# A change to a kernel

A Trainium2 kernel in raw Bass. Each change is traced through the code before it is run; then its result is given, and at the end why.

## The inputs

From the reference program:

~~~python
D_MODEL = 1024
BATCH = 1
SEQ = 256
DEPTH = 2
CHUNK = 64
N_MEM = 256
D_MIX = D_MODEL
D_GLA = D_MIX // 2
D_SGU = D_MIX - D_GLA
GLA_HEADS = 4
D_QK = D_GLA // 2
GLA_DK = D_QK // GLA_HEADS
GLA_DV = D_GLA // GLA_HEADS
GATE_RANK = 16
GATE_TEMP = 16.0
SGU_GROUPS = 4
SGU_BLOCK = 128
SGU_CH = D_SGU // SGU_GROUPS
XATTN_HEADS = 4
XATTN_DH = D_MODEL // XATTN_HEADS
N_EXPERTS = 16
N_EXPERT_GROUPS = 4
EXPERTS_PER_GROUP = N_EXPERTS // N_EXPERT_GROUPS
TOP_K = 2
D_EXPERT = D_MODEL // 2
DN_ALPHA = (2.0 * DEPTH) ** 0.25
DN_BETA = (8.0 * DEPTH) ** -0.25
LN_EPS = 1e-5
RMS_EPS = 1e-6
D_IN = 2 * D_QK + 2 * D_GLA + GATE_RANK + 2 * D_SGU
DEPTH_2 = 1
F32 = jnp.float32
EPS = 1e-6
PLE_DIM = 256
A_HEADS = 8
A_HEAD_DIM = 64
A_WIDTH = A_HEADS * A_HEAD_DIM
MOBA_BLOCK = 256
MOBA_TOPK = 3
MOBA_QCHUNK = 16
SSD_D_INNER = D_MODEL
SSD_HEAD_DIM = 64
SSD_HEADS = SSD_D_INNER // SSD_HEAD_DIM
SSD_GROUPS = 2
SSD_D_STATE = 128
SSD_CONV = 4
SSD_CHUNK = 256
MOE_GROUPS = 4
OFF_Q = 0
def setup_inputs(seed=0):
    out = dict(first_inputs(seed))
    for name, value in second_inputs(seed + 1).items():
        if name != "x":
            out[name + "_2"] = value
    return out
def setup_inputs(seed=0):
    import zlib
    import numpy as np
    out = dict(_drawn_inputs(seed))
    spreads = {}
    factors = {'d_skip_2': 5.133,
     'ssd_norm_g_2': 3.056,
     'ffn_norm_g_2': 2.682,
     'b_rg_2': 4.382,
     'b_re_2': 8.0,
     'final_norm_g_2': 2.857}
    for name, (base, spread) in spreads.items():
        noise = np.random.default_rng([zlib.crc32(name.encode()), seed]).standard_normal(out[name].shape)
        drawn = base * np.exp(spread * noise) if base else spread * noise
        out[name] = jnp.asarray(drawn.astype(out[name].dtype))
    for name, factor in factors.items():
        out[name] = (out[name] * factor).astype(out[name].dtype)
    return out
~~~

## The kernel

This version passes the check below. Parts that the changes do not touch are left out, as marked.

~~~python
from contextlib import ExitStack
import concourse.bass as bass
from concourse import mybir
F32 = mybir.dt.float32
F32R = mybir.dt.float32r
ACT = mybir.ActivationFunctionType
ALU = mybir.AluOpType
AX = mybir.AxisListType.X
P = 128
CHUNK_COLS = 2048
RAW = 4
UNIT = 1024
# ... lines 13 to 15 left out
class Counter:
    def __init__(self, eng, sem):
        self.eng, self.sem, self.n = eng, sem, 0
    def link(self, ins):
        self.n += 1
        ins.then_inc(self.sem, 1)
        self.eng.wait_ge(self.sem, self.n)
def build(nc, a, out):
    DEPTH, D = a["w_in"].shape[0], a["w_in"].shape[1]
    T = a["x"].shape[1]
    TT = T // P
    KC = D // P
    NE, FF = a["w_gate"].shape[1], a["w_gate"].shape[3]
    FC = FF // P
    DQK = a["w_a2"].shape[2]
    DGLA = a["gla_norm_g"].shape[1]
    RANK = a["w_a2"].shape[1]
    DSGU = a["sgu_ln_g"].shape[1]
    GH = 4
    DK, DV = DQK // GH, DGLA // GH
    LCH = 64
    SG = a["w_s"].shape[1]
# ... lines 38 to 43 left out
    SH = a["a_log_2"].shape[1]
    SP = D // SH
    SGR = 2
    CONV = a["conv_w_2"].shape[1]
    CDIM = a["conv_w_2"].shape[2]
    CB = CDIM // P
    XB_BLOCKS = CDIM // 512
    PLE = a["p_2"].shape[3]
# ... lines 52 to 72 left out
    moe_at = []
# ... lines 74 to 95 left out
    UNITS = 12
# ... lines 97 to 100 left out
        next_slot = H_SLOT
        plan_job(L + "routerT", L + "router")
        next_slot = H_SLOT
        plan_job(L + "pos")
    def gate_at(e):
        return UNITS * e - 4 if e else 0
    def down_at(e):
        return UNITS * e + 16 if e < NE - 1 else UNITS * e + 8
    def plan_moe(gate, up, down):
        nonlocal n_units, plain, next_slot
        moe_at.append((n_units, list(turns)))
        def halves(w):
            c = w.shape[0] // P // 2
            return [w.rearrange("(c p) n -> p c n", p=P)[:, c * j:c * j + c, :] for j in range(2)]
        for e in range(NE + 1):
            if e < NE:
                stream.extend(halves(gate[e]) + halves(up[e]))
            if e:
                stream.extend(halves(down[e - 1]))
        for _ in range(UNITS * NE):
            plain_before[n_units] = plain
            plain += 1
            n_units += 1
        next_slot = 0
    for l in range(DEPTH):
        L = f"{l}."
        plan_job(L + "xT0", L + "xT1")
        w = a["w_in"][l]
        for name, c0, small in (("qk", O_Q, ("aT", "z")), ("v", O_V, ("memT0", "memT1", "wsT", "decay", "qT")),
                                ("vs", O_VS, ("kv0", "kv1")), ("u", O_U, ("mix_sgu", "o0", "o1")), ("r", O_R, ())):
            plan_dense([cols(w, c0, j) for j in range(2)], L + name)
            if l == 0 and name == "vs":
                plan_job("colc")
            plan_job(*[L + s for s in small])
        plan_dense([cols(a["wk_x"][l], 0, j) for j in range(2)], L + "k0a", L + "k0b")
        plan_job(L + "yT0", L + "yT1")
        plan_dense([rows(a["w_out"][l], j) for j in range(4)], L + "h0", L + "h1")
        plan_dense([cols(a["wk_x"][l], 512, j) for j in range(2)], L + "k1a", L + "k1b")
        plan_dense([cols(a["wv_x"][l], 0, j) for j in range(2)], L + "xva")
        plan_job(L + "x1T0", L + "x1T1")
        for b in range(2):
            plan_dense([cols(a["wq_x"][l], 512 * b, j) for j in range(2)], L + f"q{b}a", L + f"q{b}b")
        plan_dense([cols(a["wv_x"][l], 512, j) for j in range(2)], L + "xvb")
        plan_job(L + "s0", L + "s1", L + "pT0", L + "pT1", L + "oT0", L + "oT1")
        plan_dense([rows(a["wo_x"][l], j) for j in range(4)], L + "xh0", L + "xh1")
        plan_routing(L, "x2T")
        plan_moe(a["w_gate"][l], a["w_up"][l], a["w_down"][l])
    w = a["w_in_2"][0]
    plan_job("2.xT0", "2.xT1")
    HB = 4
    columns = {"q": O_Q2, "k": O_K2, "v": O_V2} | {f"xb{b}": O_XB2 + 512 * b for b in range(XB_BLOCKS)}
    columns |= {f"{g}{b}": c0 + 512 * b for g, c0 in (("z", O_Z2), ("ga", O_GA2), ("gb", O_GB2)) for b in range(2)}
    between = {"q": ("dtT", "dt"), "v": ("s0",), "xb0": ("pT0", "s1"), "xb1": ("oT0", "pT1", "s2"), "xb2": ("oT1", "pT2", "s3"),
               "z0": ("oT2", "pT3", "cs"), "z1": ("oT3", "csT", "cb", "xs0", "xs1"), "ga0": ("csb0",), "ga1": ("y0", "csb1"),
               "gb0": ("y1", "csb2"), "gb1": ("y2", "csb3")}
    for name, c0 in columns.items():
        jobs = ("a", "b") if name[0] in "qkx" else ("",)
        plan_dense([cols(w, c0, j) for j in range(2)], *[f"2.{name}{ab}" for ab in jobs])
        plan_job(*[f"2.{small}" for small in between.get(name, ())])
    plan_dense([rows(a["w_out_a_2"][0], j) for j in range(2)], "2.ya0", "2.ya1")
    plan_job("2.y3")
    plan_job("2.uT0", "2.uT1")
    plan_dense([rows(a["w_out_b_2"][0], j) for j in range(4)], "2.yb0", "2.yb1")
    plan_job("2.mT0", "2.mT1")
    plan_dense([rows(a["w_out_2"][0], j) for j in range(4)], "2.h0", "2.h1")
    plan_routing("2.", "x1T")
    plan_moe(a["w_gate_2"][0], a["w_up_2"][0], a["w_down_2"][0])
    plan_job("2.pT")
    plan_dense([a["w_ple_proj_2"][0].rearrange("(c p) n -> p c n", p=P)], "2.pp0", "2.pp1")
# ... lines 170 to 175 stand in the diff
        def sem(name):
            return ctx.enter_context(nc.semaphore(name))
        raw = sb("raw", [P, RAW, CHUNK_COLS])
        w_high = sb("w_high", [P, SPLIT, UNIT], F32R)
        w_low = sb("w_low", [P, SPLIT, UNIT], F32R)
        act_high = sb("act_high", [P, KC, T], F32R)
        act_low = sb("act_low", [P, KC, T], F32R)
        aux_high = sb("aux_high", [P, KC, T], F32R)
        aux_low = sb("aux_low", [P, KC, T], F32R)
        x = sb("x_res", [P, TT, D])
        W1, W2, W3 = (sb(f"work{i}", [P, 2048]) for i in range(1, 4))
        with ExitStack() as dense_only:
            GA, GB = (dense_only.enter_context(nc.sbuf_tensor(f"gate_{k}", [P, 2048], F32)) for k in "ab")
            XB = dense_only.enter_context(nc.sbuf_tensor("xbc", [P, CB * T], F32))
            W0 = dense_only.enter_context(nc.sbuf_tensor("work0", [P, 2048], F32))
        x_odd = sb("x_odd", [P, KC, QUAD, 2, OWN], F32R)
        out_high, out_low = sb("out_high", [P, D], F32R), sb("out_low", [P, D], F32R)
        turner = sb("turner", [P, 3 * P + 4 * NE], F32R)
        unused = sb("unused", [P, CB * T - 2 * D - 3 * P - 4 * NE])
        picked = [sb(f"picked_{k}", [P, TT, QUAD, 2, OWN], F32R) for k in ("even", "odd")]
        norm_p = sb("norm_params", [P, 2, D])
        ident = sb("ident", [P, P])
        tri = sb("tri", [P, TT, T])
        dist = sb("dist", [P, P + T])
        later = sb("later", [P, P])
        half = sb("half", [P, 2])
        NARROW = DEPTH * RANK + 2 * NE + SH + 4
        nar_high = sb("nar_high", [P, KC, NARROW], F32R)
        nar_low = sb("nar_low", [P, KC, NARROW], F32R)
        colc = sb("colc", [P, (CONV + 1) * CB + DEPTH * SG])
        bias = sb("bias", [P, 16 + 20 + 3 * SH])
        st = sb("stats", [P, 812])
        hT = sb("hT", [P, FC, P], F32R)
        spread = sb("spread", [P, 2, 2 * P + 2 * NE], F32R)
# ... lines 210 to 216 stand in the diff
        x_loaded = [sem(f"x_loaded{t}") for t in range(TT)]
        names = """ident_ready small_loaded narrow_loaded norm_loaded rank_loaded mixp_loaded mem_loaded rows_loaded p_loaded
            consts_ready narrow_high narrow_ready act_chain dve_chain pool_chain turned_high normed
            soft_ready kdec_ready osq_ready vnorm_ready ymix_ready
            smax_ready exp_ready p_ready router_max router_exp moe_added
            conv_done xbc_ready dt_soft dt_ready e_ready m_ready u_ready usq_ready m2_ready
            arg_ready arg_exp stored picks_ready routed tok_high tok_low residual_ready""".split()
        S = {n: sem(n) for n in names}
        (picks_made, gates_high, turner_ready, x_filled, x_packed, gu_copied, hidden_filled, silu_done, hidden_done,
         hidden_high, hidden_low, slots_filled, spread_copied, gates_copied, y_high_done, y_low_done, sums_done, sum_copied,
         gate_silu, hid_ready, hid_turned, hid_high, hid_low, y_added) = (
            [sem(f"{n}{m}") for m in range(DEPTH + 1)] for n in
            """picks_made gates_high turner_ready x_filled x_packed gu_copied hidden_filled silu_done hidden_done
            hidden_high hidden_low slots_filled spread_copied gates_copied y_high_done y_low_done sums_done sum_copied
            gate_silu hid_ready hid_turned hid_high hid_low y_added""".split())
        def slot_ps(name):
            s = job[name][0]
            return ps[:, 2 * s:2 * s + 2, :].rearrange("p b n -> p (b n)")
        def slot_banks(name):
            s = job[name][0]
            return ps[:, 2 * s:2 * s + 2, :]
        def wait_full(eng, name):
            slot, turn = job[name]
            eng.wait_ge(filled[slot], turn + 1)
        def wait_released(eng, name):
            slot, turn = job[name]
            eng.wait_ge(free[slot], turn + 1)
        def frees(ins, name):
            ins.then_inc(free[job[name][0]], 1)
        def wait_unit_used(eng, n):
            if n in last_of_job:
                wait_full(eng, last_of_job[n])
            else:
                eng.wait_ge(unit_used, plain_before[n] + 1)
        def gate_used(m, e):
            return moe_at[m][0] + gate_at(e) + 3
        def up_used(m, e):
# ... lines 254 to 261 stand in the diff
        N_R = DEPTH * RANK
        N_DT = N_R + NE
        N_RE = N_DT + SH
        nar_raw = W3[:, 0:KC * NARROW].rearrange("p (c n) -> p c n", c=KC)
        b_router = bias[:, 0:16]
        b_re = bias[:, 16:36]
        dt_bias = bias[:, 36:36 + SH]
        neg_a = bias[:, 36 + SH:36 + 2 * SH]
        d_skip = bias[:, 36 + 2 * SH:36 + 3 * SH]
        rows_raw = GA[0:colc.shape[1], 1888:1888 + P]
        conv_w = [colc[:, k * CB:(k + 1) * CB] for k in range(CONV)]
        conv_b = colc[:, CONV * CB:(CONV + 1) * CB]
        b_s = [colc[:, (CONV + 1) * CB + l * SG:(CONV + 1) * CB + (l + 1) * SG] for l in range(DEPTH)]
        qk = W0[:, 0:1024].rearrange("p (t n) -> p t n", t=TT)
        v_gla = W0[:, 1024:2048].rearrange("p (t n) -> p t n", t=TT)
        silu_r = W1[:, 0:1024].rearrange("p (t n) -> p t n", t=TT)
        gelu_u = W1[:, 1024:2048].rearrange("p (t n) -> p t n", t=TT)
        gelu_v = W2[:, 0:1024].rearrange("p (t n) -> p t n", t=TT)
        log_a = W2[:, 1024:1536].rearrange("p (t n) -> p t n", t=TT)
        k_dec = W2[:, 1536:2048].rearrange("p (t n) -> p t n", t=TT)
        ymix = W3[:].rearrange("p (t n) -> p t n", t=TT)
        state = GA[:, 0:1024].rearrange("p (a c n) -> p a c n", a=PAIRS, c=NCH)
        soft = GA[:, 1024:1536].rearrange("p (t n) -> p t n", t=TT)
        aT = GA[0:RANK + 1, 1600:1600 + T]
        qT_gla = GB[:, 0:512].rearrange("p (a t) -> p a t", a=PAIRS)
        wsT = GB[:, 512:1024].rearrange("p (g t) -> p g t", g=SG)
        ws_raw = GB[:, 1024:1536].rearrange("p (g t) -> p g t", g=SG)
        osq = GB[:, 1024:2048].rearrange("p (t b n) -> p t b n", t=TT, b=2)
        gn_g, sln_g, sln_b = (XB[:, 512 * i:512 * i + 512] for i in range(3))
        w_a2 = XB[0:RANK + 1, 1536:1536 + DQK]
        summed = GA[:].rearrange("p (t n) -> p t n", t=TT)
        mem_tok = W1[:].rearrange("p (t n) -> p t n", t=TT)
        narT = W2[0:NE + 4, 1792:1792 + T]
        kT = W1[:].rearrange("p (f m) -> p f m", f=KC)
        xv = W2[:].rearrange("p (t n) -> p t n", t=TT)
        qT = W0[:].rearrange("p (f t) -> p f t", f=KC)
        prob = W3[:].rearrange("p (t h m) -> p t h m", t=TT, h=XH)
        pT = GA[:].rearrange("p (h b t) -> p h b t", h=XH, b=TT)
        silu_g = W0[:, 0:1024].rearrange("p (t n) -> p t n", t=TT)
        hid = W0[:, 1024:2048].rearrange("p (t n) -> p t n", t=TT)
        y_acc = W1[:].rearrange("p (t n) -> p t n", t=TT)
        gu_own = W2[:, 0:2 * FF]
        siluT, hidT = W2[:, 2 * FF:2 * FF + FC * OWN], W2[:, 2 * FF + FC * OWN:2 * FF + 2 * FC * OWN]
        twice = W2[:, 2 * FF + 2 * FC * OWN:2 * FF + 2 * FC * OWN + OWN]
        x_even = [v[:].rearrange("p c t -> p (c t)").rearrange("p (c e h s) -> p c e h s", c=KC // 2, e=QUAD, h=2) for v in (act_high, act_low)]
        def own_rows(e, c):
            e4 = e % QUAD
            if e // QUAD % 2:
                return x_odd[:, c, e4, :, :].rearrange("p h s -> p (h s)")
            return x_even[c // (KC // 2)][:, c % (KC // 2), e4, :, :].rearrange("p h s -> p (h s)")
        def own_group(q, g):
            if q % 2:
                return x_odd[:, 2 * g:2 * g + 2, :, :, :]
            c = 2 * g % (KC // 2)
            return x_even[2 * g // (KC // 2)][:, c:c + 2, :, :, :]
        x_tok = [v[:].rearrange("p c t -> p (c t)").rearrange("p (t n) -> p t n", t=TT) for v in (aux_high, aux_low)]
        gates = st[:, 512:512 + TT * NE].rearrange("p (t n) -> p t n", t=TT)
        def stat(at, *shape):
            n = 1
            for k in shape:
                n *= k
            flat = st[:, at:at + n]
            if len(shape) == 1:
                return flat
            dims = " ".join("abcd"[:len(shape)])
            return flat.rearrange(f"p ({dims}) -> p {dims}", **dict(zip("abcd", shape)))
        bn, mean_var, rstd = stat(0, TT, 2, 6), stat(24, TT, 2), stat(28, TT, 1)
        chunk_decay = stat(32, PAIRS, NCH)
        o_ms, o_rs = stat(40, TT, GH), stat(48, TT, GH)
        v_bn, v_mv, v_rstd = stat(64, TT, SG, 6), stat(112, TT, SG, 2), stat(128, TT, SG, 1)
        neg_max, p_sum, p_inv = stat(136, TT, XH), stat(144, TT, XH), stat(152, TT, XH)
        logits = stat(160, TT, NE + 4)
        rank, beat, top = stat(200, TT, 4, 4), stat(232, TT, 4, 4), stat(264, TT, 4, 4)
        r_max, r_sum, r_inv = stat(296, TT, 1), stat(298, TT, 1), stat(300, TT, 1)
        g_score, g_max, g_eq = stat(304, TT, 4), stat(312, TT, 1), stat(316, TT, 4)
        g_seen, g_first = stat(324, TT, 4), stat(332, TT, 4)
        probs = stat(340, TT, NE)
        g_prob, e_max, e_pick, m_sel = stat(372, TT, 4), stat(380, TT, 4), stat(388, TT, 4), stat(396, TT, 1)
        dt_in, dt_soft, dt = stat(400, TT, SH), stat(432, TT, SH), stat(464, TT, SH)
        da, cs = stat(544, TT, SH), stat(576, TT, SH)
        neg_max2, p_sum2, p_inv2 = stat(608, TT, 2), stat(612, TT, 2), stat(616, TT, 2)
        u_ms, u_rs = stat(620, TT, SGR), stat(624, TT, SGR)
        pick, at_place, slot_at = stat(672, TT, NE), stat(704, TT, NE), stat(768, TT, NE)
        slot_gate, most = stat(806, 2), stat(810, 1)
        crowded = stat(811, 1).bitcast(mybir.dt.int32)
        h_tok = W0[:].rearrange("p (t n) -> p t n", t=TT)
        q2T = W1[:, 0:1024].rearrange("p (f t) -> p f t", f=4)
        k2T = W1[:, 1024:2048].rearrange("p (f t) -> p f t", f=4)
        v2 = W2[:, 0:1024].rearrange("p (t n) -> p t n", t=TT)
        p2 = [W0[:, 1024 * k:1024 * k + 768].rearrange("p (h n) -> p h n", h=2) for k in range(2)]
        p2T = W2[:, 1024:1792].rearrange("p (h n) -> p h n", h=2)
        zs = W3[:].rearrange("p (t n) -> p t n", t=TT)
        PADW = T + CONV - 1
        pad = [(GA, GB)[k][:, 0:4 * PADW].rearrange("p (b t) -> p b t", b=4) for k in range(2)]
        xbcT = XB[:].rearrange("p (b t) -> p b t", b=CB)
        ga = GA[:].rearrange("p (t n) -> p t n", t=TT)
        gb = GB[:].rearrange("p (t n) -> p t n", t=TT)
        xs = W0[:].rearrange("p (t n) -> p t n", t=TT)
        xdt = W1[:].rearrange("p (t n) -> p t n", t=TT)
# ... lines 361 to 367 stand in the diff
            return vec.rearrange("(a n) -> a n", a=1).to_broadcast([P, n])
        norms = [(a["ln_g"][l, k], a["ln_b"][l, k]) for l in range(DEPTH) for k in range(3)]
        norms += [(a[k][0] if k != "final_norm_g_2" else a[k], None)
                  for k in ("mix_norm_g_2", "ssd_norm_g_2", "ffn_norm_g_2", "final_norm_g_2")]
        norm_need = []
        for g, b in norms:
            norm_need.append((norm_need[-1] if norm_need else 0) + (16 if b is None else 32))
        block = ctx.enter_context(nc.Block())
        @block.sync
        def _(sp):
# ... lines 378 to 387 stand in the diff
            sp.wait_ge(S["stored"], 16 * TT)
        @block.gpsimd
        def _(pool):
            chain = Counter(pool, S["pool_chain"])
            chain.link(nc.gpsimd.memset(ident[:], 0.0))
            nc.gpsimd.affine_select(ident[:], ident[:], [[-1, P]], ALU.not_equal, 1.0, base=0, channel_multiplier=1).then_inc(S["ident_ready"], 1)
            chain.link(nc.gpsimd.memset(tri[:], 1.0))
            for t in range(TT):
                chain.link(nc.gpsimd.affine_select(tri[:, t, :], tri[:, t, :], [[1, T]], ALU.is_ge, 0.0, base=-P * t, channel_multiplier=-1))
            for t in range(TT):
                at = dist[:, 0:P] if t == 0 else dist[:, P:P + T]
                chain.link(nc.gpsimd.iota(at, [[1, P * (t + 1)]], base=-P * t, channel_multiplier=-1, allow_small_or_imprecise_dtypes=True))
                chain.link(nc.gpsimd.affine_select(at, at, [[-1, P * (t + 1)]], ALU.is_ge, NEG, base=P * t, channel_multiplier=1))
            chain.link(nc.gpsimd.memset(later[:], 1.0))
            chain.link(nc.gpsimd.affine_select(later[:], later[:], [[-1, P]], ALU.is_gt, 0.0, base=0, channel_multiplier=1))
            chain.link(nc.gpsimd.memset(later[LCH:P, 0:LCH], 0.0))
            chain.link(nc.gpsimd.memset(half[:], 0.0))
            chain.link(nc.gpsimd.memset(half[0:LCH, 0:1], 1.0))
            chain.link(nc.gpsimd.memset(half[LCH:P, 1:2], 1.0))
            chain.link(nc.gpsimd.iota(slot_no[:], [[1, OWN]], base=0, channel_multiplier=0, allow_small_or_imprecise_dtypes=True))
            nc.gpsimd.memset(st[:], 0.0).then_inc(S["consts_ready"], 1)
            with nc.allow_non_contiguous_dma(reason="narrow weight columns, loaded once"):
                c0 = 0
                for i in range(2):
                    pool.wait_ge(loaded[i], 16)
                for w, k0, k in ([(a["w_in"][l], O_A, RANK) for l in range(DEPTH)]
                                 + [(a["w_router"], 0, NE), (a["w_in_2"][0], O_DT2, SH),
                                    (a["w_re_2"][0], 0, NE), (a["w_rg_2"][0], 0, 4)]):
                    src = w.rearrange("(c p) n -> p c n", p=P)[:, :, k0:k0 + k]
                    pool.dma_start(nar_raw[:, :, c0:c0 + k], src).then_inc(S["narrow_loaded"], 16)
                    c0 += k
            def load_small():
                nconv = CONV * CB
                pool.dma_start(rows_raw[0:nconv], a["conv_w_2"][0].rearrange("k (b p) -> (k b) p", p=P)).then_inc(S["rows_loaded"], 16)
                pool.dma_start(rows_raw[nconv:nconv + CB], a["conv_b_2"][0].rearrange("(b p) -> b p", p=P)).then_inc(S["rows_loaded"], 16)
                pool.dma_start(rows_raw[nconv + CB:nconv + CB + DEPTH * SG], a["b_s"].rearrange("l g p -> (l g) p")).then_inc(S["rows_loaded"], 16)
                for dst, vec in ((b_router, a["b_router"]), (b_re[:, 0:NE], a["b_re_2"][0]), (b_re[:, NE:NE + 4], a["b_rg_2"][0]),
                               (dt_bias, a["dt_bias_2"][0]), (neg_a, a["a_log_2"][0]), (d_skip, a["d_skip_2"][0])):
                    pool.dma_start(dst, bcast(vec, vec.shape[0])).then_inc(S["small_loaded"], 16)
            def load_mix_params(l):
                pool.dma_start(ws_raw, a["w_s"][l].rearrange("g t s -> t g s")).then_inc(S["mixp_loaded"], 16)
                for dst, vec in ((sln_g, a["sgu_ln_g"]), (sln_b, a["sgu_ln_b"]), (gn_g, a["gla_norm_g"])):
                    pool.dma_start(dst, bcast(vec[l], 512)).then_inc(S["mixp_loaded"], 16)
            def load_norm(k):
                if k:
                    pool.wait_ge(S["normed"], TT * k)
                g, b = norms[k]
                pool.dma_start(norm_p[:, 0, :], bcast(g, D)).then_inc(S["norm_loaded"], 16)
                if b is not None:
                    pool.dma_start(norm_p[:, 1, :], bcast(b, D)).then_inc(S["norm_loaded"], 16)
            def load_layer(l):
                pool.dma_start(w_a2[0:RANK], a["w_a2"][l]).then_inc(S["rank_loaded"], 16)
                pool.dma_start(w_a2[RANK:RANK + 1], a["b_a"][l].rearrange("(a n) -> a n", a=1)).then_inc(S["rank_loaded"], 16)
                pool.dma_start(mem_tok, a["mem"][0].rearrange("(t p) n -> p t n", p=P)).then_inc(S["mem_loaded"], 16)
                load_mix_params(l)
            load_layer(0)
            load_small()
            load_norm(0)
            for l in range(DEPTH):
                if l:
                    pool.wait_ge(S["normed"], TT * 3 * l)
                    load_layer(l)
                load_norm(3 * l + 1)
                load_norm(3 * l + 2)
                load_norm(3 * l + 3)
            load_norm(3 * DEPTH + 1)
            load_norm(3 * DEPTH + 2)
            load_norm(3 * DEPTH + 3)
            pool.wait_ge(S["m2_ready"], TT)
            pool.dma_start(p_tok, a["p_2"][0, 0].rearrange("(t p) n -> p t n", p=P)).then_inc(S["p_loaded"], 16)
        @block.tensor
        def _(pe):
            n = 0
            def begin(name):
                slot, turn = job[name]
                if turn:
                    pe.wait_ge(free[slot], turn)
# ... lines 465 to 471 left out
            def unit_ready(n):
                pe.wait_ge(low_ready, n + 1)
# ... lines 474 to 530 left out
            def turn_tiles(src, names, ready=None, before=0):
                for t, name in enumerate(names):
# ... lines 533 to 560 left out
            def experts(m):
# ... lines 562 to 567 left out
                n = moe_at[m][0] + UNITS * NE
            def residual(m, start, stop):
                for t, s in enumerate(SUM_SLOTS):
# ... lines 571 to 573 left out
            def experts_all(m):
                n0, at = moe_at[m]
                G, U, TS, Y0 = (ps[:, 2 * s:2 * s + 2, :] for s in (G_SLOT, U_SLOT, T_SLOT, Y0_SLOT))
                residual(m, start=False, stop=True)
                for s in range(SLOTS):
                    pe.wait_ge(free[s], at[s])
# ... lines 580 to 614 left out
            def experts_own(m):
                n0, at = moe_at[m]
# ... lines 617 to 667 left out
                for s in range(SLOTS):
                    pe.wait_ge(free[s], at[s])
# ... lines 670 to 706 left out
            def sums_started(m):
                pe.wait_ge(S["residual_ready"], m + 1)
                for s in SUM_SLOTS:
                    pe.wait_ge(free[s], moe_at[m][1][s])
# ... lines 711 to 725 left out
            for l in range(DEPTH):
# ... lines 727 to 768 left out
                if l == 0:
                    begin("colc")
                    pe.wait_ge(S["rows_loaded"], 48)
                    rows_n = colc.shape[1]
# ... lines 773 to 838 left out
                operand_ready(L + "oT0", L + "oT1")
# ... lines 840 to 848 left out
            def scores(k):
                begin(f"2.s{k}")
                for t in range(TT):
                    for par in range(2):
                        rows = slice(AD * par, AD * par + AD)
                        at = slice(0, P) if t == 0 else slice(P, P + T)
                        i = pe.matmul(slot_banks(f"2.s{k}")[:, par, at], q2T[rows, k, t * P:t * P + P], k2T[rows, k, 0:P * (t + 1)], start=True, stop=True)
# ... lines 856 to 910 left out
                pe.wait_ge(S["m_ready"], k + 1)
                operand_ready("2.xs0", "2.xs1")
                for h in range(HB):
                    hh = HB * k + h
                    for t in range(TT):
                        dst = slot_banks(f"2.y{k}")[:, t, h * SP:h * SP + SP]
                        if t == 0:
                            i = pe.matmul(dst, decay2[:, h, 0:P], xdt[:, 0, hh * SP:hh * SP + SP], start=True, stop=True)
                        else:
                            pe.matmul(dst, decay2[:, h, P:T], xdt[:, 0, hh * SP:hh * SP + SP], start=True, stop=False)
                            i = pe.matmul(dst, decay2[:, h, T:T + P], xdt[:, 1, hh * SP:hh * SP + SP], start=False, stop=True)
                full(i, f"2.y{k}")
            dense_turned("2.q")
            narrow("2.dt", N_DT, SH)
            dense_turned("2.k")
            dense_cols("2.v")
            operand_ready("2.qa", "2.qb", "2.ka", "2.kb", "2.v")
            scores(0)
            dense_turned("2.xb0")
            weights_turned(0)
            scores(1)
            for b in (1, 2):
                dense_turned(f"2.xb{b}")
                values_mixed(b - 1)
                weights_turned(b)
                scores(b + 1)
            dense_cols("2.z0")
            values_mixed(2)
            weights_turned(3)
            cumulative()
            dense_cols("2.z1")
            values_mixed(3)
            sources()
            dense_cols("2.ga0")
            decays(0)
            for k, name in enumerate(("2.ga1", "2.gb0", "2.gb1")):
                dense_cols(name)
                scanned(k)
                decays(k + 1)
            operand_ready(*[f"2.oT{k}" for k in range(AH // 2)])
            dense_rows(("2.ya0", "2.ya1"), 2, AUX)
            scanned(3)
            turn_tiles(zs, ("2.uT0", "2.uT1"), S["normed"], TT * (3 * DEPTH + 1))
            operand_ready("2.uT0", "2.uT1")
            dense_rows(("2.yb0", "2.yb1"), 4, AUX)
            turn_tiles(ga, ("2.mT0", "2.mT1"), S["m2_ready"])
            operand_ready("2.mT0", "2.mT1")
            dense_rows(("2.h0", "2.h1"), 4)
            turn_tiles(h_tok, ("2.x1T0", "2.x1T1"), S["normed"], TT * (3 * DEPTH + 2))
            operand_ready("2.x1T0", "2.x1T1")
            narrow("2.router", N_RE, NE + 4)
            sums_started(DEPTH)
            places("2.pos", DEPTH)
            experts(DEPTH)
            pe.wait_ge(S["p_loaded"], 16)
            turn(p_tok, "2.pT", PLE)
            operand_ready("2.pT")
            dense_rows(("2.pp0", "2.pp1"), 1, AUX)
            turn_tiles(x, ("2.x2T0", "2.x2T1"), S["moe_added"])
            operand_ready("2.x2T0", "2.x2T1")
            dense_rows(("2.pg0", "2.pg1"), 4)
            assert n == N_UNITS
        @block.scalar
        def _(act):
            chain = Counter(act, S["act_chain"])
            n = 0
            A = nc.scalar.activation
            def split(count):
                nonlocal n
# ... lines 980 to 986 stand in the diff
                    n += 1
            def turned_high(dst, names, width=4):
                for k, name in enumerate(names):
                    wait_full(act, name)
                    src = slot_ps(name)[:, 0:width * T].rearrange("p (c t) -> p c t", t=T)
                    A(dst[:, width * k:width * k + width, :], src, ACT.Copy).then_inc(S["turned_high"], 1)
            def tiles_high(dst, names):
                for t, name in enumerate(names):
                    wait_full(act, name)
                    A(dst[:, :, t * P:t * P + P], slot_ps(name).rearrange("p (c s) -> p c s", s=P), ACT.Copy).then_inc(S["turned_high"], 1)
            def narrow_copied(name, width):
                wait_full(act, name + "T")
                frees(A(narT[0:width], slot_ps(name + "T")[0:width, 0:T], ACT.Copy), name + "T")
            def read_out(name, dst, func=ACT.Copy, scale=1.0, width=512):
                wait_full(act, name)
                frees(A(dst, slot_banks(name)[:, :, 0:width], func, scale=scale), name)
            def experts(m):
                nonlocal n
                act.wait_ge(S["routed"], m + 1)
                first = n
                with act.If(act.value_load(crowded[0:1, 0:1], min_val=0, max_val=1) == 0):
                    experts_own(m)
                assert n == moe_at[m][0] + UNITS * NE + SPLIT
                n = first
                with act.Else():
                    experts_all(m)
                assert n == moe_at[m][0] + UNITS * NE + SPLIT
            def experts_all(m):
                G, TS = ps[:, 2 * G_SLOT:2 * G_SLOT + 2, :], ps[:, 2 * T_SLOT:2 * T_SLOT + 2, :]
                split(2)
                for e in range(NE):
                    wait_unit_used(act, gate_used(m, e))
                    if e:
                        act.wait_ge(hid_ready[m], e)
                    A(silu_g, G, ACT.Silu).then_inc(gate_silu[m], 1)
                    act.wait_ge(hid_turned[m], e + 1)
                    A(aux_high[:, 0:FC, :], TS.rearrange("p b n -> p (b n)").rearrange("p (c t) -> p c t", t=T), ACT.Copy).then_inc(hid_high[m], 1)
                    split(UNITS if e < NE - 1 else 4 + SPLIT)
            def experts_own(m):
                HS, YS = (ps[:, 2 * s:2 * s + 2, :] for s in (H_SLOT, Y_SLOT))
                flat = lambda b: b.rearrange("p b n -> p (b n)")
                def packed(q, g, src):
                    act.wait_ge(x_filled[m], GROUPS * q + g + 1)
                    for_slots = own_group(q, g).rearrange("p c e h s -> p h (c e) s")
                    A(for_slots, src.rearrange("p h (k s) -> p h k s", s=OWN), ACT.Copy).then_inc(x_packed[m], 1)
                def silu(e):
                    act.wait_ge(hidden_filled[m], e + 1)
                    A(siluT, HS[:, 1, 0:FC * OWN], ACT.Silu).then_inc(silu_done[m], 1)
                def hidden(e):
                    act.wait_ge(hidden_done[m], e + 1)
                    if e:
                        wait_unit_used(act, down_used(m, e - 1))
                    A(hT[:, :, 0:OWN], hidT.rearrange("p (c s) -> p c s", c=FC), ACT.Copy).then_inc(hidden_high[m], 1)
                def gate_up(e):
                    wait_unit_used(act, up_used(m, e))
                    A(gu_own, flat(HS), ACT.Copy).then_inc(gu_copied[m], 1)
                def places_turned(e):
                    act.wait_ge(slots_filled[m], e + 1)
                    A(spread[:, e % 2, :], HS[:, 0, 0:2 * P + 2 * NE], ACT.Copy).then_inc(spread_copied[m], 1)
                def output(e):
                    wait_unit_used(act, down_used(m, e))
                    act.wait_ge(gates_copied[m], e + 1)
                    A(out_high[:], flat(YS), ACT.Copy, scale=slot_gate[:, e % 2:e % 2 + 1]).then_inc(y_high_done[m], 1)
                for k, scale in enumerate((1.0, 0.0, 1.0)):
                    at_k = (P + 2 * NE) * k
                    A(turner[:, at_k:at_k + P], ident[:], ACT.Copy, scale=scale)
                for t in range(TT):
                    at_t = (P + 2 * NE) * t + P
                    i = A(turner[:, at_t:at_t + NE], gates[:, t, :], ACT.Copy)
# ... lines 1056 to 1075 left out
                for t, s in enumerate(SUM_SLOTS):
# ... lines 1077 to 1080 left out
            for l in range(DEPTH):
# ... lines 1082 to 1120 left out
                for b in range(2):
                    for k, ab in enumerate("ab"):
# ... lines 1123 to 1130 left out
                for b in range(2):
                    split(4)
                    for k, ab in enumerate("ab"):
# ... lines 1134 to 1148 left out
                turned_high(act_high, (L + "oT0", L + "oT1"))
# ... lines 1150 to 1163 left out
            def exponentials(k):
                act.wait_ge(S["smax_ready"], TT * DEPTH + k + 1)
                pk = p2[k % 2]
                for t, at in enumerate((slice(0, P), slice(P, P + T))):
                    for par in range(2):
                        i = A(pk[:, par, at], pk[:, par, at], ACT.Exp, bias=neg_max2[:, t, par:par + 1], accum_out=p_sum2[:, t, par:par + 1])
# ... lines 1170 to 1177 left out
            def columns_turned(name, dst, scale=1.0):
                for k, ab in enumerate("ab"):
# ... lines 1180 to 1213 left out
            for k, (name, dst, b) in enumerate((("ga0", ga, 0), ("ga1", ga, 1), ("gb0", gb, 0), ("gb1", gb, 1))):
# ... lines 1215 to 1223 left out
            tiles_high(aux_high, ("2.uT0", "2.uT1"))
# ... lines 1225 to 1235 left out
            turned_high(aux_high, ("2.pT",), PLE // P)
# ... lines 1237 to 1244 left out
        def _(dve):
# ... lines 1246 to 1250 left out
            def split(count):
                nonlocal n
                for _ in range(count):
                    if n < N_UNITS:
                        dve.wait_ge(high_ready, n + 1)
                        V.tensor_tensor(split_unit(n)[1], raw_unit(n), split_unit(n)[0].bitcast(F32), ALU.subtract).then_inc(low_ready, 1)
                    n += 1
            def turned_low(low, high, names, width=4):
                nonlocal turned
                for k, name in enumerate(names):
# ... lines 1261 to 1265 left out
            def tiles_low(low, high, names):
                nonlocal turned
                for t, name in enumerate(names):
                    turned += 1
                    dve.wait_ge(S["turned_high"], turned)
                    at = slice(t * P, t * P + P)
                    frees(V.tensor_tensor(low[:, :, at], slot_ps(name).rearrange("p (c s) -> p c s", s=P),
                                          high[:, :, at].bitcast(F32), ALU.subtract), name)
            def rsqrt(at, count):
                v = st[:, at:at + count]
# ... lines 1276 to 1284 left out
            def layer_norm(k, src, splits=0, arrived=None):
# ... lines 1286 to 1298 left out
                for t in range(TT):
                    link(V.scalar_tensor_tensor(src[:, t, :], src[:, t, :], mean_var[:, t, 0:1], norm_p[:, 0, :], ALU.subtract, ALU.mult))
                    V.scalar_tensor_tensor(x[:, t, :], src[:, t, :], rstd[:, t, :], norm_p[:, 1, :], ALU.mult, ALU.add).then_inc(S["normed"], 1)
            def rms_norm(k, src, dst, scratch):
# ... lines 1303 to 1308 left out
                for t in range(TT):
                    V.scalar_tensor_tensor(dst[:, t, :], src[:, t, :], rstd[:, t, :], norm_p[:, 0, :], ALU.mult, ALU.mult).then_inc(S["normed"], 1)
            def add_branch(names, dst, scale):
                for t, name in enumerate(names):
# ... lines 1313 to 1396 left out
            def tokens_low(src, scale, m):
                dve.wait_ge(S["tok_high"], m + 1)
                V.tensor_tensor(x_tok[1], src, x_tok[0].bitcast(F32), ALU.subtract).then_inc(S["tok_low"], 1)
                V.tensor_scalar(y_acc, x[:], scale, None, ALU.mult).then_inc(S["residual_ready"], 1)
                dve.wait_ge(S["residual_ready"], m + 1)
            def experts(m):
# ... lines 1403 to 1407 left out
                assert n == moe_at[m][0] + UNITS * NE + SPLIT
# ... lines 1409 to 1411 left out
                assert n == moe_at[m][0] + UNITS * NE + SPLIT
            def experts_all(m):
# ... lines 1414 to 1416 left out
                for e in range(NE):
# ... lines 1418 to 1425 left out
                    split(UNITS if e < NE - 1 else 4)
                    wait_unit_used(dve, down_used(m, e))
                    for t, y in enumerate((Y0, TS)):
# ... lines 1429 to 1480 left out
            for l in range(DEPTH):
# ... lines 1482 to 1517 left out
                for t in range(TT):
                    for g in range(SG):
                        at = slice(g * P, g * P + P)
                        i = V.scalar_tensor_tensor(gelu_v[:, t, at], gelu_v[:, t, at], v_mv[:, t, g, 0:1], sln_g[:, at], ALU.subtract, ALU.mult)
                link(i)
                for t in range(TT):
                    for g in range(SG):
                        at = slice(g * P, g * P + P)
                        i = V.scalar_tensor_tensor(gelu_v[:, t, at], gelu_v[:, t, at], v_rstd[:, t, g, :], sln_b[:, at], ALU.mult, ALU.add)
                i.then_inc(S["vnorm_ready"], 1)
                if l == 0:
                    dve.wait_ge(S["small_loaded"], 96)
                    wait_full(dve, "colc")
                    frees(V.tensor_copy(colc[:], slot_ps("colc")[:, 0:colc.shape[1]]), "colc")
# ... lines 1532 to 1550 left out
                for t in range(TT):
                    for g in range(SG):
                        at = slice(g * P, g * P + P)
                        i = V.scalar_tensor_tensor(ymix[:, t, DGLA + g * P:DGLA + g * P + P], slot_banks(L + "mix_sgu")[:, t, at],
                                                   b_s[l][:, g:g + 1], gelu_u[:, t, at], ALU.add, ALU.mult)
# ... lines 1556 to 1561 left out
                for t in range(TT):
                    for par in range(2):
                        for k in range(PAIRS):
                            at = slice((2 * k + par) * DV, (2 * k + par + 1) * DV)
                            i = V.scalar_tensor_tensor(ymix[:, t, at], slot_banks(L + f"o{t}")[:, par, k * P:k * P + P],
                                                       o_rs[:, t, PAIRS * par + k:PAIRS * par + k + 1], gn_g[:, at], ALU.mult, ALU.mult)
# ... lines 1568 to 1592 left out
                turned_low(act_low, act_high, (L + "oT0", L + "oT1"))
# ... lines 1594 to 1606 left out
            rms_norm(3 * DEPTH, x, h_tok, W3[:].rearrange("p (t n) -> p t n", t=TT))
# ... lines 1608 to 1657 left out
            def scan_added(k):
                wait_full(dve, f"2.y{k}")
                at = slice(HB * SP * k, HB * SP * (k + 1))
                frees(V.tensor_tensor(xs[:, :, at], xs[:, :, at], slot_banks(f"2.y{k}")[:, :, 0:HB * SP], ALU.add), f"2.y{k}")
# ... lines 1662 to 1725 left out
            for t in range(TT):
                for g in range(SGR):
                    at = slice(g * 512, g * 512 + 512)
                    i = V.scalar_tensor_tensor(zs[:, t, at], zs[:, t, at], u_rs[:, t, g:g + 1], norm_p[:, 0, at], ALU.mult, ALU.mult)
                i.then_inc(S["normed"], 1)
            tiles_low(aux_low, aux_high, ("2.uT0", "2.uT1"))
# ... lines 1732 to 1754 left out
            turned_low(aux_low, aux_high, ("2.pT",), PLE // P)
# ... lines 1756 to 1765 left out
def kernel(**inputs):
# ... lines 1767 to 1771 left out
    for name, value in inputs.items():
        value = np.ascontiguousarray(value)
        arrays[f"in_{name}"] = value
        args[name] = nc.dram_tensor(f"in_{name}", value.shape, mybir.dt.from_np(value.dtype), kind="ExternalInput").ap()
    shape = inputs["x"].shape
    out = nc.dram_tensor("out", shape, F32, kind="ExternalOutput").ap()
    build(nc, args, out)
    return run_bass_kernel_spmd(nc, [arrays], core_ids=[0]).results[0]["out"]
~~~

## The check

Each version is built for the chip and then run in the instruction-level simulator with its race detector on. The run must end, and the outputs must be finite and agree with the reference within bounds. A version can fail by a data race, a semaphore race, a deadlock, NaN or inf, wrong values, a read of memory that it has not written, or a refusal by the build. The simulator fills memory that was never written with NaN and refuses most reads of bytes that still belong to an earlier tile.

## Change 1, to the kernel above

~~~diff
--- before.py
+++ after.py
@@ -170,6 +170,18 @@
     plan_job("2.x2T0", "2.x2T1")
     plan_dense([rows(a["w_ple_gate_2"][0], j) for j in range(4)], "2.pg0", "2.pg1")
     N_UNITS = n_units
+    expert_loads = {at // 2 + k: m for m, (at, _) in enumerate(moe_at) for k in range(UNITS // 2 * NE)}
+    raw_slot, raw_turn, raw_behind = [], [], []
+    newest = [-1] * (RAW + 2)
+    loads_of = [0] * (RAW + 2)
+    for n in range(N_UNITS // 2):
+        since = n - moe_at[expert_loads[n]][0] // 2 if n in expert_loads else 0
+        slot = min(range(RAW + (since >= 4) + (since >= 8)), key=lambda k: newest[k])
+        raw_slot.append(slot)
+        raw_behind.append(newest[slot])
+        loads_of[slot] += 1
+        raw_turn.append(loads_of[slot])
+        newest[slot] = n
     with ExitStack() as ctx:
         def sb(name, shape, dt=F32):
             return ctx.enter_context(nc.sbuf_tensor(name, shape, dt))
@@ -210,7 +222,7 @@
         slot_no = sb("slot_no", [P, OWN])
         csT = W2[0:SH, HB * 384:HB * 384 + T]
         ps = ctx.enter_context(nc.psum_tensor("ps", [P, 2 * SLOTS, 512], F32))
-        loaded = [sem(f"loaded{i}") for i in range(RAW)]
+        loaded = [sem(f"loaded{i}") for i in range(RAW + 2)]
         high_ready, low_ready, unit_used = sem("high_ready"), sem("low_ready"), sem("unit_used")
         filled = [sem(f"filled{i}") for i in range(SLOTS)]
         free = [sem(f"free{i}") for i in range(SLOTS)]
@@ -254,8 +266,19 @@
             return moe_at[m][0] + gate_at(e) + 7
         def down_used(m, e):
             return moe_at[m][0] + down_at(e) + 3
+        def raw_tile(n):
+            k = raw_slot[n]
+            if k < RAW:
+                return raw[:, k, :]
+            return (W3[:], x[:].rearrange("p t n -> p (t n)"))[k - RAW]
         def raw_unit(u):
-            return raw[:, u // 2 % RAW, UNIT * (u % 2):UNIT * (u % 2) + UNIT]
+            return raw_tile(u // 2)[:, UNIT * (u % 2):UNIT * (u % 2) + UNIT]
+        def wait_lent(eng, n):
+            m = expert_loads[n]
+            if raw_slot[n] == RAW + 1:
+                eng.wait_ge(S["residual_ready"], m + 1)
+            else:
+                wait_full(eng, f"{m}.oT1" if m < DEPTH else "2.uT1")
         def split_unit(u):
             return w_high[:, u % SPLIT, :], w_low[:, u % SPLIT, :]
         N_A = [l * RANK for l in range(DEPTH)]
@@ -361,7 +384,7 @@
         decay2 = W2[:, 0:HB * 384].rearrange("p (h n) -> p h n", h=HB)
         cbT = XB[:, 0:768].rearrange("p (g n) -> p g n", g=SGR)
         usq = XB[:, 768:768 + 2048].rearrange("p (t n) -> p t n", t=TT)
-        p_tok = W3[:, 0:TT * PLE].rearrange("p (t n) -> p t n", t=TT)
+        p_tok = norm_p[:, 1, 0:TT * PLE].rearrange("p (t n) -> p t n", t=TT)
         pp = W2[:].rearrange("p (t n) -> p t n", t=TT)
         sig = W3[:].rearrange("p (t n) -> p t n", t=TT)
         def bcast(vec, n):
@@ -378,10 +401,12 @@
             for t in range(TT):
                 sp.dma_start(x[:, t, :], a["x"][0, t * P:t * P + P, :]).then_inc(x_loaded[t], 16)
             for n, src in enumerate(stream):
-                if n >= RAW:
-                    sp.wait_ge(low_ready, 2 * (n - RAW) + 2)
-                dst = raw[:, n % RAW, :].rearrange("p (c n) -> p c n", c=src.shape[1])
-                sp.dma_start(dst, src).then_inc(loaded[n % RAW], 16)
+                if raw_behind[n] >= 0:
+                    sp.wait_ge(low_ready, 2 * raw_behind[n] + 2)
+                if n in expert_loads and raw_slot[n] >= RAW and expert_loads.get(raw_behind[n]) != expert_loads[n]:
+                    wait_lent(sp, n)
+                dst = raw_tile(n).rearrange("p (c n) -> p c n", c=src.shape[1])
+                sp.dma_start(dst, src).then_inc(loaded[raw_slot[n]], 16)
             for t in range(TT):
                 sp.wait_ge(S["normed"], TT * (len(norms) - 1) + t + 1)
                 sp.dma_start(out[0, t * P:t * P + P, :], sig[:, t, :]).then_inc(S["stored"], 16)
@@ -980,7 +1005,7 @@
                 for _ in range(count):
                     if n < N_UNITS:
                         c = n // 2
-                        act.wait_ge(loaded[c % RAW], 16 * (c // RAW + 1))
+                        act.wait_ge(loaded[raw_slot[c]], 16 * raw_turn[c])
                         if n >= SPLIT:
                             wait_unit_used(act, n - SPLIT)
                         A(split_unit(n)[0], raw_unit(n), ACT.Copy).then_inc(high_ready, 1)
~~~

### Trace

1. The diff, hunk by hunk.
 - After `N_UNITS`: a planning loop builds `raw_slot`, `raw_turn`, `raw_behind` over six slots. Slot 4 is open at `since >= 4`, slot 5 at `since >= 8`.
 - `loaded`: 4 to 6 semaphores.
 - `raw_tile`, `raw_unit`, `wait_lent`: slot 4 is `W3`, slot 5 is `x`. Waits use `residual_ready` or a `filled` count.
 - `p_tok`: from `W3[:, 0:512]` to `norm_p[:, 1, 0:512]`.
 - SP stream: waits on `low_ready` for the predecessor, then `wait_lent`.
 - ACT `split`: waits `loaded[raw_slot[c]] >= 16 * raw_turn[c]`.

2. Slot plan by hand. All of `newest` is -1, so loads 0, 1, 2, 3 take slots 0, 1, 2, 3 with behind -1. Load 4 takes slot 0, behind 0. Up to the first MoE this equals the old `n % 4`. Let B be the first load of an MoE. B..B+3 use the four raw slots. B+4 sees slot 4 with the oldest `newest` (-1, or a load of an earlier MoE) and takes it. B+5, B+6, B+7 take the slots of B, B+1, B+2. B+8 takes slot 5. B+9 takes the slot of B+3, and B+10 takes slot 4, behind B+4. An MoE has 16*6 = 96 loads, matching `UNITS // 2 * NE`. The stream adds 4 loads for expert 0, 6 for each of experts 1..15, and 2 at the end: 96. After it, `since` is 0 and only slots 0..3 are offered.

3. Are the semaphore counts sound? `raw_turn` is the per-slot ordinal, so the slot's kth DMA brings 16k. The next DMA in a slot waits `low_ready >= 2 * behind + 2`. DVE's low step waits `high_ready`, and ACT's high step waits `loaded`. The earlier DMA has therefore reached its full 16 before the next starts. Two transfers never share a semaphore in flight, which is the hazard the Trainium skill's DMA page describes. GpSimd's `wait_ge(loaded[i], 16)` for i = 0, 1 still sees loads 0 and 1.

4. Shapes. `W3[:]` is [P, 2048]; `x` as `p t n -> p (t n)` is [P, 2*1024]. Expert halves have c = 4 by 512 or c = 2 by 1024, both 2048 columns. All are fp32 in SBUF, legal for DMA, ACT and DVE. SBUF does not grow. Semaphores grow by two: 72 per-MoE ones, 45 named ones and 19 others stay under the 256 on the core, of which some are reserved.

5. Is `x` dead when B+8 lands? DVE's `tokens_low` waits `tok_high` (ACT has read its source), subtracts, then runs `V.tensor_scalar(y_acc, x[:], scale, ...)` with the `residual_ready` increment. `wait_lent` waits for m + 1, so that DVE read has completed and the residual lives in `y_acc` (W1).

6. PE also turns `x` for the x2T jobs in layers 0 and 1, and `residual_ready` alone does not name that read. SP is in order, and B+7 waits for `low_ready` of B+2, units 4 and 5 of the MoE. The assertion at the end of `experts` has n at MoE end plus SPLIT, so a constant SPLIT units are split before `experts` starts. SPLIT is in left-out lines; `gate_at` and `split(4)` fit 4. With 4, unit 4 needs `wait_unit_used` of MoE unit 0, which PE uses after routing and its turns. The PSUM page of the Trainium skill says matmuls start and complete in program order, so the turns are finished.

7. When is `x` written again? The next `layer_norm`, or the `moe_added` sum, follows the experts. Their sums need every expert unit used by PE, which needs its `low_ready`, so both readers of the slot-5 tile are done. The final residual is likewise taken from `y_acc` at `residual_ready`; the final addition itself is left out.

8. Is `W3` dead for m < DEPTH? It holds `prob`. PE turns it into the pT jobs, then produces oT0 and oT1. `wait_full` on `{m}.oT1` comes after those reads. The following layer norm uses `summed` in GA and statistics in `st`; printed `layer_norm` has no scratch argument. `nar_raw` was overwritten by `ymix` long before. After the MoE, `ymix` and the `rms_norm(3 * DEPTH, x, h_tok, W3...)` scratch are written by DVE once it has waited for the experts' sums, which need its last low reads done, and those follow ACT's high reads.

9. For m = DEPTH, `W3` holds `zs`, turned by PE into 2.uT0 and 2.uT1, and the wait is on 2.uT1. B+3 also waits for `low_ready` of B-1, the last `w_out_2` load. With SPLIT = 4 its unit 7 needs unit 3 used, hence mT turned and `m2_ready` reached. Use of W3 in the merge is thereby past too.

10. Does the ffn `rms_norm` take `W3` as scratch? The W3 load may run before that norm. Its call is in lines 1732 to 1754, left out. The old `p_tok` load does not decide it, since `load_norm(3 * DEPTH + 3)` before it waits `normed >= 18`, after the norm. GA is free once mT is turned, so another scratch was available. No printed line shows a W3 access there. This remains the open risk.

11. `p_tok` in `norm_p[:, 1, 0:512]`: TT*PLE = 512 fits in 1024. Row 1 is last loaded for norm 5 and read by layer norm 5. Norms 6 to 9 have b = None, and the printed `rms_norm` and u-norm lines read row 0 only. The p DMA follows the wait for `normed >= 18`, and PE waits `p_loaded >= 16` before turning it. The final gain goes to row 0, disjoint. This also clears the conflict that W3 would have had with expert loads; `sig` in W3 is written after the experts.

12. Deadlock? SP blocks at B+4 on oT1 or uT1; all dense loads and B..B+3 are already issued, and PE needs no MoE load to reach it. At B+8 it blocks on `residual_ready`, which routing reaches with at most units 0..3 split, from B and B+1. B+10 has behind B+4 in the same MoE, so no new lend wait is made. On a second MoE, `expert_loads.get(raw_behind)` is another m and the wait is made afresh.

13. Both branches of the crowded test use the same n sequence and `split`, so the dynamic path leaves counts equal.

14. The riskiest new access is the early DMA into W3 for the last MoE, closed by `wait_full` on 2.uT1 together with the `low_ready` wait, with the unseen norm scratch left as residual doubt. The x lending is closed by `residual_ready` and the order of splits. No printed line gives a fault, so the forecast is that it passes; a data race over W3 is the main alternative.

Verdict before the run: it passes the check (chance of passing: 77 in 100).

### Result

The version passed the check. It also gave the right result on a Trainium2 chip.

## Why change 1 passed

A near version deadlocked:

~~~text
DeadlockException: Deadlock detected!
simulate(): machine quiescent with 8 timeline(s) still parked — deadlock:
  Core 0: DVE waits for ACT, ACT waits for SP, SP waits for DVE.
  The program has branches, so an instruction said to be still to come may never run.
  Core 0: DVE is stuck at I-23826 (TensorTensor, kernel.py:1280): high_ready (Sem106) is 62 and must be >= 63. ACT I-18367 (Activation, kernel.py:1010) would add 1, but comes 1 instruction after I-18366, where ACT is stuck; 1287 more instructions would add to it.
[cut]
~~~

From that version to this one:

~~~diff
--- before.py
+++ after.py
@@ -176,5 +176,6 @@
     loads_of = [0] * (RAW + 2)
     for n in range(N_UNITS // 2):
-        slot = min(range(RAW + 2 if n in expert_loads else RAW), key=lambda k: newest[k])
+        since = n - moe_at[expert_loads[n]][0] // 2 if n in expert_loads else 0
+        slot = min(range(RAW + (since >= 4) + (since >= 8)), key=lambda k: newest[k])
         raw_slot.append(slot)
         raw_behind.append(newest[slot])
~~~

The easiest break is a lent buffer requested too early on SP's in-order stream. Slot 5 is `x`, and its first load in each MoE waits `residual_ready >= m + 1`. DVE gives that increment in `tokens_low`, but the first expert units are split before it. ACT's printed `experts_all` splits 2 + 15 * 12 + 4 + SPLIT units and must end at `moe_at[m][0] + UNITS * NE + SPLIT`, where `UNITS * NE` is 192, so ACT enters `experts` with six expert units already split. If SP stops on a load those units need, the cycle closes.

The near version offered all six slots from the first expert load. Layer 0 plans 30 dense loads, so B = 30. Load 30 takes slot 4 and load 31 slot 5, so SP waits for the residual before issuing load 31. Load 31 carries units 62 and 63. The message shows DVE at `high_ready` 62, needing 63: unit 62. ACT waits for SP and SP for DVE. Load 31 has nothing behind it in its slot, so the only wait in SP's code before its DMA is the one on `residual_ready`.

`slot = min(range(RAW + (since >= 4) + (since >= 8)), ...)` keeps the first four loads in `raw` and lets `x` be taken only at B+8, unit 16 of the MoE, far beyond the early splits. `W3` opens at B+4 behind `wait_full` on oT1 or uT1, which needs no expert load. Overwrites are held by `low_ready` of `raw_behind`, and `p_tok` left `W3`. The rule comes from the code and the message.

The trace in hindsight. The forecast was right. Step 12 decided it, with the slot order of step 2: B+4 stops only on oT1 or uT1, and B+8 on `residual_ready` after the early units have their data. The near message confirms that this wait is the dangerous one. The counts in steps 6, 9 and 12 are false. The assert at the end of `experts` does not say that SPLIT units are split before it starts; with the printed ACT splits it gives six, whatever SPLIT is. PE uses the first expert unit only in its own `experts`, so this points to a SPLIT of at least 6, not 4. Step 6's proof therefore falls: units 4 and 5 can be split before MoE unit 0 is used, so their `wait_unit_used` does not show that PE's turns of `x` are finished. That order must come from left-out lines before `residual_ready`, and the pass only shows no conflict in the run taken. Step 9's conclusion survives: with SPLIT = 6, unit 7 of `w_out_2` needs its unit 1 used, which also follows the mT turn. Step 12 should count units 0..5, from B, B+1 and B+2; all three loads are in `raw` and come before B+4, so its conclusion stands. Step 10 left open the ffn norm's scratch in left-out lines; the pass with the race detector shows no conflict on `W3` in the run taken. Step 13 rested on left-out branch bodies; which branch of the crowded test ran is not shown.

To carry over. When an in-order load stream borrows a buffer behind a compute semaphore, count which loads the computing engines consume before giving that semaphore, and check that all of them are issued before the borrowing load.
